# A change to a kernel

A Trainium2 kernel in raw Bass. Each change is traced through the code before it is run; then its result is given, and at the end why.

## The inputs

From the reference program:

~~~python
D_MODEL = 1024
BATCH = 1
SEQ = 1024
DEPTH = 1
D_MIX = D_MODEL
CONV_WIDTH = D_MIX // 2
CONV_K = 3
RWKV_WIDTH = D_MIX - CONV_WIDTH
RWKV_HEAD = 64
RWKV_HEADS = RWKV_WIDTH // RWKV_HEAD
LORA_DECAY = 64
LORA_ICLR = 64
LORA_GATE = 128
RWKV_COLS = 3 * RWKV_WIDTH + LORA_DECAY + LORA_ICLR + LORA_GATE
IN_COLS = 3 * CONV_WIDTH + RWKV_COLS
N_EXPERTS = 32
TOP_K = 4
D_FF = D_MODEL
SWIGLU_LIMIT = 7.0
SWIGLU_ALPHA = 1.702
EXPERT_BLOCK = 128
RMS_EPS = 1e-5
GN_EPS = 64e-5
kernel_name = "hybrid_shortconv_rwkv7_moe_block"
_drawn_inputs = setup_inputs
def setup_inputs(seed: int = 0) -> dict:
    key = jax.random.key(seed)
    ks = jax.random.split(key, 26)
    f32 = jnp.float32
    L, D, H, N = DEPTH, D_MODEL, RWKV_HEADS, RWKV_HEAD
    def nrm(k, shape, scale):
        return jax.random.normal(k, shape, f32) * scale
    return {
        "x": nrm(ks[0], (BATCH, SEQ, D), 1.0),
        "norm_mix_w": 1.0 + nrm(ks[1], (L, D), 0.02),
        "w_in": nrm(ks[2], (L, D, IN_COLS), D ** -0.5),
        "conv_w": nrm(ks[3], (L, CONV_K, CONV_WIDTH), CONV_K ** -0.5),
        "mu_shift": jax.random.uniform(ks[4], (L, RWKV_COLS), f32, 0.0, 1.0),
        "w0": jax.random.uniform(ks[5], (L, RWKV_WIDTH), f32, -6.0, 1.0),
        "w_decay_up": nrm(ks[6], (L, LORA_DECAY, RWKV_WIDTH), 0.1),
        "a0": nrm(ks[7], (L, RWKV_WIDTH), 0.3),
        "w_iclr_up": nrm(ks[8], (L, LORA_ICLR, RWKV_WIDTH), 0.1),
        "w_gate_up": nrm(ks[9], (L, LORA_GATE, RWKV_WIDTH), LORA_GATE ** -0.5),
        "k_k": 0.85 + nrm(ks[10], (L, RWKV_WIDTH), 0.05),
        "k_a": 1.0 + nrm(ks[11], (L, RWKV_WIDTH), 0.05),
        "r_k": nrm(ks[12], (L, H, N), 0.1),
        "ln_x_w": 1.0 + nrm(ks[13], (L, RWKV_WIDTH), 0.02),
        "ln_x_b": nrm(ks[14], (L, RWKV_WIDTH), 0.02),
        "w_out": nrm(ks[15], (L, D_MIX, D), D_MIX ** -0.5),
        "norm_ffn_w": 1.0 + nrm(ks[16], (L, D), 0.02),
        "router_w": nrm(ks[17], (L, D, N_EXPERTS), D ** -0.5),
        "router_b": nrm(ks[18], (L, N_EXPERTS), 0.01),
        "gu_w": nrm(ks[19], (L, N_EXPERTS, D, 2 * D_FF), D ** -0.5),
        "gu_b": nrm(ks[20], (L, N_EXPERTS, 2 * D_FF), 0.01),
        "dn_w": nrm(ks[21], (L, N_EXPERTS, D_FF, D), D_FF ** -0.5),
        "dn_b": nrm(ks[22], (L, N_EXPERTS, D), 0.01),
        "norm_final_w": 1.0 + nrm(ks[23], (D,), 0.02),
    }
def setup_inputs(seed=0):
    import zlib
    import numpy as np
    out = dict(_drawn_inputs(seed))
    spreads = {}
    factors = {'ln_x_b': 3.048, 'gu_b': 8.0, 'dn_b': 8.0, 'norm_final_w': 2.907}
    for name, (base, spread) in spreads.items():
        noise = np.random.default_rng([zlib.crc32(name.encode()), seed]).standard_normal(out[name].shape)
        drawn = base * np.exp(spread * noise) if base else spread * noise
        out[name] = __import__('jax').numpy.asarray(drawn.astype(out[name].dtype))
    for name, factor in factors.items():
        out[name] = (out[name] * factor).astype(out[name].dtype)
    return out
~~~

## The kernel

This version passes the check below. Parts that the changes do not touch are left out, as marked.

~~~python
import concourse.bass as bass
from concourse import mybir
from contextlib import ExitStack
import math
import numpy as np
FP = mybir.dt.float32
I32 = mybir.dt.int32
ALU = mybir.AluOpType
ACT = mybir.ActivationFunctionType
AX = mybir.AxisListType
P = 128
T = 1024
D = 1024
KT = D // P
TT = T // P
HALF = 512
# ... lines 17 to 23 left out
E = 32
TOPK = 4
F = 1024
C = 160
REST = C - P
SIZES = [P, 144, C]
PIECES = P // REST
PW = D // PIECES
ENTRY = 2 + 2 * PIECES
ROUNDS = -(-T // C)
LIST = ROUNDS * C
# ... lines 35 to 42 left out
NWM = 54
# ... lines 44 to 75 left out
class Chain:
    def __init__(self, eng, sem, base=0):
        self.eng, self.sem, self.base, self.n = eng, sem, base, 0
    def link(self, ins):
        self.n += 1
        ins.then_inc(self.sem, 1)
        self.eng.wait_ge(self.sem, self.base + self.n)
def build(nc, x, w_in_t, prm_d, lora_d, wgate_d, normw_d, w_out, router_w, router_b, gub_d, gu_w, dn_w,
          dn_b, consts_d, list0_d, entry_d, out, conv_d, bonus_d, xn_d, acc_d, list_d):
    ctx = ExitStack()
    with ctx:
        def sem(name):
            return ctx.enter_context(nc.semaphore(name))
        def sb(name, shape, dt=FP):
            return ctx.enter_context(nc.sbuf_tensor(name, shape, dt))
        arena = sb("arena", [P, 196 * 256])
        def at(kb, *shape):
            n = math.prod(shape)
            o = int(kb * 256)
            v = arena[:, o:o + n]
            if len(shape) == 2:
                v = v.rearrange("p (a b) -> p a b", b=shape[1])
            elif len(shape) == 3:
                v = v.rearrange("p (a b c) -> p a b c", b=shape[1], c=shape[2])
            elif len(shape) == 4:
                v = v.rearrange("p (a b c d) -> p a b c d", b=shape[1], c=shape[2], d=shape[3])
            return v
        ps = ctx.enter_context(nc.psum_tensor("ps", [P, 8, HALF], FP))
        cst = sb("cst", [P, K_MIX])
        prm = sb("prm_sb", [P, NPRM])
        omka = sb("omka", [P, RT])
        stat = sb("stat", [P, 3, TT])
        cL = sb("cL", [P, RT, NCH])
        ident = cst[:, K_ID:K_ID + P]
        ones2 = cst[:, K_ONES2:K_ONES2 + P]
        xs = at(0, TT, D)
        sqj = at(32, D)
# ... lines 113 to 118 left out
        xnT = at(96, KT, T)
        win = at(128, 3, KT * P)
# ... lines 121 to 142 left out
        centre = sb("centre", [P, P])
        woA, woB = at(80, RT, D), at(176, RT, D)
        h_sb = at(96, TT, D)
        xres = [at(64 + 4 * s, D) for s in range(2)]
        sqj2 = at(72, D)
        xn2 = [at(76, D), at(172, D)]
# ... lines 149 to 165 stand in the diff
        spare = sb("spare", [P, 1])
        gsum = sb("gsum", [P, TT])
        slot_f = sb("slot_f", [P, TOPK])
        slot_i = sb("slot_i", [P, TT, TOPK], I32)
        entry = sb("entry", [P, TT, TOPK, ENTRY], I32)
# ... lines 171 to 177 stand in the diff
        xg = at(48, D)
        xg2 = at(52, PW)
        xT = at(136, KT, C)
        actT = at(144, KT, C)
        dnb, dnb2 = at(152, D), at(156, PW)
        Yt = at(160, D)
        Y2 = at(164, PW)
        gub = at(168, E * 2 * KT)
        gub1 = at(170, E * 2 * KT)
        gt, lt, sgm = ([at(172 + 2 * k + s, C) for s in range(2)] for k in range(3))
        idx_g = sb("idx_g", [P, 2], I32)
        idx_g2 = sb("idx_g2", [P, 2], I32)
        idx_s = sb("idx_s", [P, 2], I32)
        idx_s2 = sb("idx_s2", [P, 2], I32)
        hf = at(0, TT, D)
        fin = at(32, TT, D)
        nw3 = at(186, D)
        sqj3 = at(68, D)
# ... lines 196 to 245 left out
        s_xz, s_sz = sem("xg_zero"), sem("sizes_ready")
# ... lines 247 to 258 left out
        s_hot, s_rank, s_rku, s_slot = sem("experts_chosen"), sem("ranks"), sem("ranks_used"), sem("slots")
# ... lines 260 to 262 left out
        s_wt = [sem(f"expert_w{u}") for u in range(6)]
        s_ig, s_gx, s_is, s_sc = (sem("gather_list_in"), sem("tokens_gathered"), sem("scatter_list_in"),
                                  sem("rows_scattered"))
        s_xt, s_xe, s_gu, s_gd, s_g1, s_gs, s_act = (sem("xT"), sem("xT_copied"), sem("gu"), sem("gu_read"), sem("glu"),
                                                     sem("glu_sigmoid"), sem("act_ready"))
        s_dn, s_db, s_yr, s_ye, s_l1 = sem("dn"), sem("dn_bias_in"), sem("y_rows"), sem("dn_read"), sem("lin")
        s_md = sem("experts_done")
        s_fi, s_o, s_out = sem("final_inputs"), sem("out_ready"), two("written")
        s_ai = sem("sums_written")
        CODE_SHIFT = 32
        MOE_SHIFT = 6
        SHARED = 4
        NR = 2 + 3 * RT
        def decay_products(i):
            return 8 * i - 2 if i else 0
        def iclr_products(i):
            return 8 * i + 2 if i else 2
        def norm_products(i):
            return 8 * i + 4
        def bonus_products(i):
            return 8 * i + 8 if i < RT - 1 else 8 * i + 6
        def weights_of(e, u):
            src = gu_w if u < 4 else dn_w
            o = u * HALF if u < 4 else (u - 4) * HALF
            return src[bass.ds(e, 1), :, o:o + HALF].rearrange("a (k p) n -> p (a k) n", p=P)
        def rounds(eng, body):
            body(0)
            eng.wait_ge(s_flag, 1)
            with eng.Fori(1, ROUNDS) as r:
                need = eng.value_load(flags[0:1, bass.ds(r, 1)], min_val=0, max_val=1)
                with eng.If(need > 0):
# ... lines 294 to 298 left out
        def _(sp):
# ... lines 300 to 313 left out
            with sp.Fori(1, RT) as i:
                for j in range(3):
                    sp.wait_ge(s_pcv, 6 * i + 2 * j - 4)
                    sp.dma_start(win[:, (NR + j) % 3, :],
                                 w_in_t[bass.ds(NR + 3 * i + j, 1)].rearrange("a p n -> (a p) n")
                                 ).then_inc(s_wcv[j], 16)
            sp.wait_ge(s_z, 2)
            def stage_bkv(c, s):
                sp.dma_start(BKc[s], BK[:, :, bass.ds(c, 1), :, :].rearrange("p r c k t -> p (r c) k t")
                             ).then_inc(s_st[s], 16)
                sp.dma_start(Vc[s], V[:, :, bass.ds(c * L, L)]).then_inc(s_st[s], 16)
            def stage_ar(c, s):
                sp.dma_start(ARc[s], AR[:, :, bass.ds(c, 1), :, :].rearrange("p r c k t -> p (r c) k t")
# ... lines 327 to 336 left out
            with sp.Fori(0, NCH // 2 - 1) as it:
# ... lines 338 to 353 left out
            for u in range(3):
                sp.dma_start(wslot[u], weights_of(0, u)).then_inc(s_wt[u], 16)
# ... lines 356 to 370 left out
            def bias_in(e):
                row = dn_b[e:e + 1, :] if isinstance(e, int) else dn_b[bass.ds(e, 1), :]
                sp.dma_start(dnb, row.to_broadcast([P, D])).then_inc(s_db, 16)
                for g in range(PIECES):
                    sp.dma_start(dnb2[g * REST:(g + 1) * REST, :],
                                 row[:, g * PW:(g + 1) * PW].to_broadcast([REST, PW])).then_inc(s_db, 16)
            sp.wait_ge(s_lg, TT)
            sp.dma_start(gub, gub_d).then_inc(s_mi, 16)
            bias_in(0)
            sp.dma_start(nw3, normw_d[1]).then_inc(s_fi, 16)
# ... lines 381 to 386 stand in the diff
                with sp.Fori(lo, E) as e:
                    for u in range(6):
                        n = r * E + e
                        if u < 4:
                            sp.wait_ge(s_gu, 8 * n + 2 * u - 6)
# ... lines 392 to 398 stand in the diff
            for g in range(GROUPS):
                lo, hi = g * GROUP, (g + 1) * GROUP
                sp.dma_start(hf[:, lo:hi, :], acc_d[lo * P:hi * P, :].rearrange("(t p) n -> p t n", p=P)
                             ).then_inc(s_x[g], 16)
            for t in range(TT):
                sp.wait_ge(s_o, t + 1)
                sp.dma_start(out[t * P:(t + 1) * P, :], fin[:, t, :]).then_inc(s_out[t % 2], 16)
            for k in range(2):
                sp.wait_ge(s_out[k], 16 * TT // 2)
        @block.gpsimd
# ... lines 409 to 415 stand in the diff
                pool.dma_start(bonus_d[i], bonus_st[:, i % 2, :]).then_inc(s_bo[i % 2], 16)
                if i == 0:
                    pool.dma_start(list_d, list0_d).then_inc(s_l0, 16)
            for k in range(2):
                pool.wait_ge(s_bo[k], 16 * RT // 2)
            with pool.Fori(0, RT) as i:
                pool.wait_ge(s_cd, 2 * i + 3)
                pool.dma_start(conv_d[bass.ds(i, 1)].rearrange("a p n -> (a p) n"), conv_st[:, 0, :]).then_inc(s_cvo, 16)
                pool.wait_ge(s_cvo, 16 * i + 16)
                pool.sem_inc(s_cvr, 1)
            pool.wait_ge(s_z, 2)
            bd1 = cst[:, K_M1T:K_M1T + L].unsqueeze(1).to_broadcast([P, RT, L])
            i2 = cst[:, K_ID2:K_ID2 + L].unsqueeze(1).to_broadcast([P, RT, L])
            with pool.Fori(0, NCH // 2) as it:
                for s in range(2):
# ... lines 431 to 433 left out
                    nc.gpsimd.tensor_tensor(TTst[s], TTst[s], i2, ALU.add).then_inc(s_tt0[s], 1)
# ... lines 435 to 446 left out
            for t in range(TT):
                pool.wait_ge(s_slot, t + 1)
                for k in range(TOPK):
                    pool.indirect_dma_start(list_d, bass.IndirectOffsetOnAxis(ap=slot_i[:, t, k:k + 1], axis=0),
                                            entry[:, t, k, :], None).then_inc(s_ls, 16)
            pool.wait_ge(s_ls, 16 * TT * TOPK)
# ... lines 453 to 455 left out
            def list_in(e, r, big, little, sem_in):
                o = e * LIST + r * C
                pool.dma_start(big[:, :], list_d[bass.ds(o, P), 0:2]).then_inc(sem_in, 16)
                pool.dma_start(little[:, :], list_d[bass.ds(o + P, REST), 2:ENTRY].rearrange("j (g c) -> g j c", c=2)
                               ).then_inc(sem_in, 16)
            def gather(e, r, m):
                pool.wait_ge(s_gx, 32 * m)
                pool.sem_inc(s_pool_apart, 1)
# ... lines 464 to 466 left out
                pool.sem_inc(s_pool_apart, 1)
                pool.indirect_dma_start(xg, None, xn_d, bass.IndirectOffsetOnAxis(ap=idx_g[:, 0:1], axis=0),
                                        bounds_check=T - 1, oob_is_err=False).then_inc(s_gx, 16)
                pool.indirect_dma_start(xg2, None, xn_pieces, bass.IndirectOffsetOnAxis(ap=idx_g2[:, 0:1], axis=0),
                                        bounds_check=PIECES * T - 1, oob_is_err=False).then_inc(s_gx, 16)
            def rows_out(e, r, free):
                n = r * E + e
                gather(e + 1, r, r * (E + 1) + e + 1)
                if not free:
                    pool.wait_ge(s_sc, 32 * n)
                    pool.sem_inc(s_scr, 1)
                list_in(e, r, idx_s, idx_s2, s_is)
                pool.wait_ge(s_is, 32 * n + 32)
                pool.wait_ge(s_yr, 3 * n + 3)
                pool.sem_inc(s_pool_apart, 1)
                pool.indirect_dma_start(acc_d, bass.IndirectOffsetOnAxis(ap=idx_s[:, 0:1], axis=0), Yt, None,
                                        compute_op=ALU.add).then_inc(s_sc, 16)
                pool.indirect_dma_start(acc_pieces, bass.IndirectOffsetOnAxis(ap=idx_s2[:, 0:1], axis=0), Y2, None,
                                        compute_op=ALU.add).then_inc(s_sc, 16)
            def expert_rows(r):
                gather(0, r, r * (E + 1))
                if isinstance(r, int):
                    pool.wait_ge(s_ai, 16 * TT)
                    rows_out(0, r, True)
                    with pool.Fori(1, E) as e:
                        rows_out(e, r, False)
                else:
                    with pool.Fori(0, E) as e:
# ... lines 495 to 498 left out
            pool.sem_inc(s_md, 1)
        @block.scalar
        def _(act):
# ... lines 502 to 504 left out
            def evacuate_act(t):
                act.wait_ge(s_tr, 2 * t + 1)
                for k in range(4):
                    last = nc.scalar.activation(xnT[:, k, t * P:(t + 1) * P],
                                                ps[:, 4 + 2 * (t % 2), k * P:(k + 1) * P], ACT.Copy,
                                                scale=prm[:, NWM + k:NWM + k + 1])
# ... lines 511 to 535 left out
            def norm_root(i):
                for h in range(2):
                    act.wait_ge(s_pm, norm_products(i) + h + 1)
                    nc.scalar.activation(W8[:, h * HALF:(h + 1) * HALF], ps[:, 6 + h, :], ACT.Sqrt).then_inc(s_nr, 1)
            for i in range(RT):
# ... lines 541 to 556 left out
                nc.scalar.activation(W3, W2, ACT.Exp, scale=-KAPPA).then_inc(s_ex, 1)
                nc.scalar.activation(W1, W1, ACT.Exp, scale=-KAPPA).then_inc(s_ex, 1)
                act.wait_ge(s_ex, 3 * i + 1)
                nc.scalar.activation(W2, W2, ACT.Exp, scale=KAPPA).then_inc(s_ex, 1)
# ... lines 561 to 566 left out
            with act.Fori(0, RT) as i:
                for h in range(2):
# ... lines 569 to 573 left out
                    nc.scalar.copy(ccs[:, h * HALF:(h + 1) * HALF], ps[:, ring_pair(NR) + h, :]).then_inc(s_ccp, 1)
            lo, hi = slice(0, N), slice(N, P)
            act.wait_ge(s_z, 2)
            with act.Fori(0, NCH // 2) as it:
# ... lines 578 to 605 left out
                for s in range(2):
# ... lines 607 to 610 left out
                    nc.scalar.copy(YF[:, :, bass.ds((2 * it + s) * L, L)],
                                   ps[:, 4 * s + 1, 0:RT * L].rearrange("p (r i) -> p r i", i=L)).then_inc(s_yc[s], 1)
            def square(i):
                for h in range(2):
                    act.wait_ge(s_cn, 2 * i + h + 1)
                    nc.scalar.activation(gn_sq[i % 2][:, h * HALF:(h + 1) * HALF], ps[:, 2 * (i % 2) + h, :],
                                         ACT.Square).then_inc(s_ysq, 1)
            square(0)
            for i in range(RT):
# ... lines 620 to 625 left out
                for h in range(2):
                    act.wait_ge(s_vp, 2 * i + h + 1)
                    nc.scalar.activation(gn_sd[i % 2][:, h * HALF:(h + 1) * HALF], ps[:, 4 + h, :], ACT.Ln,
                                         bias=gneps[:, :], scale=1.0 / N).then_inc(s_va, 1)
                act.wait_ge(s_va, 2 * i + 2)
                nc.scalar.activation(gn_sd[i % 2], gn_sd[i % 2], ACT.Exp, scale=-0.5).then_inc(s_sd, 1)
            for t in range(TT + 2):
# ... lines 633 to 638 left out
                if t >= 2:
                    u = t - 2
                    act.wait_ge(s_ex2, u + 1)
                    nc.scalar.activation(gates[:, u, :], gates[:, u, :], ACT.Exp, accum_out=gsum[:, u:u + 1]
# ... lines 643 to 652 left out
            gate, gate2 = idx_s[:, 1:2].bitcast(FP), idx_s2[:, 1:2].bitcast(FP)
            def copy_xT(m):
                for q in range(2):
                    act.wait_ge(s_xt, 3 * m + q + 1)
                    nc.scalar.copy(xT[:, 4 * q:4 * q + 4, 0:P], ps[:, 4 + q, :].rearrange("p (k c) -> p k c", c=P)
                                   ).then_inc(s_xe, 1)
                act.wait_ge(s_xt, 3 * m + 3)
                nc.scalar.copy(xT.rearrange("p (g k) c -> p k g c", k=2)[:, :, :, P:C],
                               ps[:, 7, 0:2 * P].rearrange("p (k g j) -> p k g j", k=2, g=PIECES)).then_inc(s_xe, 1)
            def expert_act(r):
                copy_xT(r * (E + 1))
                with act.Fori(0, E) as e:
                    n = r * E + e
                    for f in range(KT):
                        act.wait_ge(s_g1, 8 * n + f + 1)
# ... lines 668 to 679 stand in the diff
                    act.wait_ge(s_x[g], 32)
                    act.wait_ge(s_sq2, TT + t)
                    nc.scalar.activation(sqj3, hf[:, t, :], ACT.Square, accum_out=stat3[:, 0, t:t + 1]
                                         ).then_inc(s_sq2, 1)
                act.wait_ge(s_ms2, TT + g + 1)
                w = slice(g * GROUP, (g + 1) * GROUP)
                nc.scalar.activation(stat3[:, 1, w], stat3[:, 1, w], ACT.Sqrt).then_inc(s_rt2, 1)
        @block.vector
        def _(dve):
            ch = Chain(dve, s_dv)
            nwm = prm[:, NWM:NWM + KT]
            def evacuate_dve(t):
# ... lines 692 to 694 left out
                nc.vector.tensor_tensor(xnT[:, k:KT, t * P:(t + 1) * P], src[:, k:KT, :],
                                        nwm[:, k:KT].unsqueeze(2).to_broadcast([P, KT - k, P]), ALU.mult
                                        ).then_inc(s_tv, 1)
            dve.wait_ge(s_par, 2 * 16)
            for g in range(4):
                w = slice(2 * g, 2 * g + 2)
                dve.wait_ge(s_sq, 2 * g + 2)
                nc.vector.tensor_scalar(stat[:, 1, w], stat[:, 0, w], 1.0 / D, RMS_EPS, ALU.mult, ALU.add
                                        ).then_inc(s_ms, 1)
                dve.wait_ge(s_rt, g + 1)
                ch.link(nc.vector.reciprocal(stat[:, 2, w], stat[:, 1, w]))
# ... lines 706 to 715 left out
            ch.link(nc.vector.tensor_scalar(omka[:, :], prm[:, KAW:KAW + RT], -1.0, 1.0, ALU.mult, ALU.add))
            def shift(n, dst, wait=None):
# ... lines 718 to 721 left out
                ch.link(nc.vector.tensor_tensor(W6, past, now, ALU.subtract))
                mu = {0: 12, 1: 13}.get(n, (n - 2) % 3 * RT + (n - 2) // 3)
                nc.vector.scalar_tensor_tensor(out=dst, in0=W6, scalar=prm[:, MU + mu:MU + mu + 1], in1=now,
                                               op0=ALU.mult, op1=ALU.add).then_inc(s_pu, 1)
# ... lines 726 to 728 left out
            def bonus_product(i):
# ... lines 730 to 732 left out
                nc.vector.tensor_tensor(bonus_st[:, i % 2, 0:HALF], ps[:, 6, :], V[:, i, 0:HALF], ALU.mult)
                nc.vector.tensor_tensor(bonus_st[:, i % 2, HALF:T], ps[:, 7, :], V[:, i, HALF:T],
                                        ALU.mult).then_inc(s_bu, 1)
            for i in range(RT):
# ... lines 737 to 739 left out
                for c in range(NCH):
                    w = slice(c * L, (c + 1) * L)
                    last = nc.vector.tensor_tensor_scan(W2[:, w], W1[:, w], W1[:, w], 0.0, ALU.add, ALU.max)
                ch.link(last)
                nc.vector.tensor_tensor(W1, W2, W1, ALU.subtract).then_inc(s_cu, 1)
# ... lines 745 to 753 left out
                ch.link(nc.vector.tensor_scalar(W6, W4, prm[:, KAW + i:KAW + i + 1], omka[:, i:i + 1], ALU.mult, ALU.add))
                ch.link(nc.vector.tensor_tensor(q_k, q_k, W6, ALU.mult))
                dve.wait_ge(s_ex, 3 * i + 3)
                cv = [a.rearrange("p (c t) -> p c t", t=L) for a in (W4, q_k, W2, W1, W7)]
                lo, hi = slice(0, N), slice(N, P)
# ... lines 759 to 762 left out
                ch.link(nc.vector.tensor_scalar(W8, W8, 1e-12, None, ALU.max))
                ch.link(nc.vector.reciprocal(W8, W8))
                ch.link(nc.vector.tensor_tensor(W7, W7, W8, ALU.mult))
                ch.link(nc.vector.tensor_tensor(W4, W4, W7, ALU.mult))
# ... lines 767 to 774 left out
            with dve.Fori(0, RT) as i:
# ... lines 776 to 788 left out
                for h in range(2):
                    dve.wait_ge(s_pcv, 6 * i + 4 + h + 1)
                    dve.wait_ge(s_cvr, i + 1)
                    nc.vector.tensor_tensor(conv_st[:, 0, h * HALF:(h + 1) * HALF], t_cv[:, h * HALF:(h + 1) * HALF],
                                            ps[:, ring_pair(NR + 2) + h, :], ALU.mult).then_inc(s_cd, 1)
            dve.wait_ge(s_cd, 2 * RT + 1)
            dve.sem_inc(s_z, 2)
            lo, hi = slice(0, N), slice(N, P)
            nc.vector.memset(gneps[:, :], GN_EPS)
            nc.vector.scalar_tensor_tensor(out=centre[:, :], in0=ones2, scalar=-1.0 / N, in1=ident,
                                           op0=ALU.mult, op1=ALU.add).then_inc(s_ctr, 1)
            nc.vector.memset(St[0], 0.0).then_inc(s_zv, 1)
            dve.wait_ge(s_zv, 1)
            mg = cst[:, K_MG:K_MG + P].unsqueeze(1).to_broadcast([P, RT, P])
            m1 = cst[:, K_M1:K_M1 + L].unsqueeze(1).to_broadcast([P, RT, L])
            i2 = cst[:, K_ID2:K_ID2 + L].unsqueeze(1).to_broadcast([P, RT, L])
            with dve.Fori(0, NCH // 2) as it:
                cc = Chain(dve, s_cst, it * 2)
                for s in range(2):
# ... lines 808 to 811 left out
                    decay = cL[:, :, bass.ds(2 * it + s, 1)].unsqueeze(3).to_broadcast([P, RT, 1, 2 * L])
                    def scale_bk():
                        nc.vector.tensor_tensor(BKs[s].rearrange("p r k t -> p r (k t)").unsqueeze(2),
                                                BKc[s].rearrange("p r k t -> p r (k t)").unsqueeze(2),
# ... lines 816 to 826 left out
                    cc.link(nc.vector.tensor_tensor(Tst[s], MAt[s][:, 0], m1, ALU.mult))
                    nc.vector.tensor_tensor(Tst[s], Tst[s], i2, ALU.add).then_inc(s_t[s], 1)
                for l in range(len(LEVELS)):
                    me = cst[:, K_ME + l * L:K_ME + (l + 1) * L].unsqueeze(1).to_broadcast([P, RT, L])
# ... lines 831 to 835 left out
                    for s in range(2):
                        b = 4 * s
                        if l < 4:
                            dve.wait_ge(s_pe_f[s], 4 * it + l + 1)
                            dve.wait_ge(s_t[s], 5 * it + l + 1)
                            nc.vector.tensor_tensor(Tst[s], ps[:, b + 2, 0:RT * L].rearrange("p (r i) -> p r i", i=L),
                                                    Tst[s], ALU.add).then_inc(s_t[s], 1)
# ... lines 843 to 847 left out
                        nc.vector.tensor_tensor(TTst[s], ps[:, b + 1, 0:RT * L].rearrange("p (r i) -> p r i", i=L),
                                                TTst[s], ALU.add).then_inc(s_tt[s], 1)
                for s in range(2):
# ... lines 851 to 855 left out
                    decay = cL[:, :, bass.ds(2 * it + s, 1)].to_broadcast([P, RT, L])
# ... lines 857 to 867 left out
                    nc.vector.tensor_tensor(St[1 - s], ps[:, b + 3, 0:RT * L].rearrange("p (r i) -> p r i", i=L),
                                            Sc, ALU.add).then_inc(s_s[s], 1)
            dve.wait_ge(s_pi, 16 * (RT + 2))
            for i in range(RT):
                y = mixT[:, RT + i, :]
                dve.wait_ge(s_sd, i + 1)
                for h in range(2):
                    w = slice(h * HALF, (h + 1) * HALF)
# ... lines 876 to 879 left out
                dve.wait_ge(s_nm, i + 1)
                ch.link(nc.vector.scalar_tensor_tensor(out=y, in0=y, scalar=prm[:, LNB + i:LNB + i + 1],
                                                       in1=bonus_in[:, i, :], op0=ALU.add, op1=ALU.add))
                dve.wait_ge(s_gp, 2 * i + 2)
# ... lines 884 to 891 stand in the diff
                dve.wait_ge(s_op, 2 * t + 2)
                b = 2 * (t % 2)
                nc.vector.tensor_tensor(h_sb[:, t, 0:HALF], ps[:, b, :], xres[t % 2][:, 0:HALF], ALU.add)
                nc.vector.tensor_tensor(h_sb[:, t, HALF:D], ps[:, b + 1, :], xres[t % 2][:, HALF:D],
                                        ALU.add).then_inc(s_h, 1)
            def list_slots(u):
                one_hot = hot4[u % 2]
                dve.wait_ge(s_g4, u + 1)
                ch.link(nc.vector.reciprocal(gsum[:, u:u + 1], gsum[:, u:u + 1]))
                ch.link(nc.vector.tensor_scalar(gates[:, u, :], gates[:, u, :], gsum[:, u:u + 1], None, ALU.mult))
                nc.vector.tensor_copy(entry[:, u, :, :].rearrange("p k (c two) -> p k c two", two=2)[:, :, :, 1].bitcast(FP),
                                      gates[:, u, :].unsqueeze(2).to_broadcast([P, TOPK, PIECES + 1]))
# ... lines 904 to 910 stand in the diff
            for t in range(TT + 2):
                if t < TT:
                    residual(t)
                if t >= 2:
                    list_slots(t - 2)
                if t < TT:
                    dve.wait_ge(s_sq2, t + 1)
                    nc.vector.tensor_scalar(stat2[:, 1, t:t + 1], stat2[:, 0, t:t + 1], 1.0 / D, RMS_EPS,
                                            ALU.mult, ALU.add).then_inc(s_ms2, 1)
                    dve.wait_ge(s_rt2, t + 1)
                    ch.link(nc.vector.reciprocal(stat2[:, 2, t:t + 1], stat2[:, 1, t:t + 1]))
# ... lines 922 to 927 left out
                                                   in1=nw2, op0=ALU.mult, op1=ALU.mult).then_inc(s_xn2, 1)
                if 1 <= t <= TT:
                    u = t - 1
                    one_hot, chosen = hot4[u % 2], hots[u % 2]
# ... lines 932 to 961 stand in the diff
                with dve.Fori(0, E) as e:
                    n = r * E + e
                    for f in range(KT):
                        b = f % 2
                        dve.wait_ge(s_gu, 8 * n + f + 1)
                        nc.vector.tensor_scalar(gt[b], ps[:, b, 0:C], gub[:, bass.ds(e * 16 + 2 * f, 1)], LIMIT,
# ... lines 968 to 974 stand in the diff
                        dve.wait_ge(s_l1, 8 * n + f + 1)
# ... lines 976 to 987 stand in the diff
                w = slice(g * GROUP, (g + 1) * GROUP)
                dve.wait_ge(s_sq2, TT + (g + 1) * GROUP)
                nc.vector.tensor_scalar(stat3[:, 1, w], stat3[:, 0, w], 1.0 / D, RMS_EPS, ALU.mult, ALU.add
                                        ).then_inc(s_ms2, 1)
                dve.wait_ge(s_rt2, TT + g + 1)
                ch.link(nc.vector.reciprocal(stat3[:, 2, w], stat3[:, 1, w]))
# ... lines 994 to 997 left out
        def _(pe):
            for _ in range(CODE_SHIFT):
                pe.sem_inc(s_pe_apart, 1)
            def project(slot, bank, h):
                for kt in range(KT):
                    last = nc.tensor.matmul(ps[:, bank + h, :], win[:, slot, kt * P:(kt + 1) * P],
                                            xnT[:, kt, h * HALF:(h + 1) * HALF], start=kt == 0, stop=kt == KT - 1)
# ... lines 1005 to 1013 left out
            def bonus(i):
# ... lines 1015 to 1019 left out
                for h in range(2):
                    nc.tensor.matmul(ps[:, 6 + h, :], ones2, W8[:, h * HALF:(h + 1) * HALF],
# ... lines 1022 to 1049 left out
            def norm(i):
                pe.wait_ge(s_sk, i + 1)
                for h in range(2):
                    pe.wait_ge(s_sg, 4 * i + 2 + h + 1)
                    nc.tensor.matmul(ps[:, 6 + h, :], ones2, W8[:, h * HALF:(h + 1) * HALF],
                                     start=True, stop=True).then_inc(s_pm, 1)
            for i in range(RT):
# ... lines 1057 to 1059 left out
                for h in range(2):
                    if i:
                        pe.wait_ge(s_nr, 2 * i + h - 1)
                    nc.tensor.matmul(ps[:, 6 + h, :], lora[0:LORA, i * P:(i + 1) * P],
                                     tdwa[0:LORA, h * HALF:(h + 1) * HALF], start=True, stop=True).then_inc(s_pm, 1)
# ... lines 1065 to 1067 left out
                for h in range(2):
                    pe.wait_ge(s_sg, 4 * i + h + 1)
                    nc.tensor.matmul(ps[:, 6 + h, :], lora[LORA:P, i * P:(i + 1) * P],
                                     tdwa[LORA:P, h * HALF:(h + 1) * HALF], start=True, stop=True).then_inc(s_pm, 1)
# ... lines 1072 to 1096 left out
            with pe.Fori(0, NCH // 2) as it:
# ... lines 1098 to 1120 left out
                for l in range(len(LEVELS)):
                    for s in range(2):
                        b = 4 * s
                        if l == 0:
                            pe.wait_ge(s_bs, 2 * it + s + 1)
                            pe.wait_ge(s_ac, 2 * it + s + 1)
                            pe.sem_inc(s_pe_apart, 1)
# ... lines 1128 to 1137 left out
                        pe.sem_inc(s_pe_apart, 1)
# ... lines 1139 to 1142 left out
                    if l == 0:
                        for s in range(2):
                            b = 4 * s
                            pe.wait_ge(s_bc[s], 2 * it + 2)
                            pe.sem_inc(s_pe_apart, 1)
# ... lines 1148 to 1151 left out
                    for s in range(2):
# ... lines 1153 to 1158 left out
                        pe.sem_inc(s_pe_apart, 1)
# ... lines 1160 to 1168 left out
                for s in range(2):
# ... lines 1170 to 1172 left out
                    pe.sem_inc(s_pe_apart, 1)
# ... lines 1174 to 1180 left out
                for s in range(2):
# ... lines 1182 to 1188 left out
                    pe.sem_inc(s_pe_apart, 1)
# ... lines 1190 to 1211 left out
            def centred(i):
                if i >= 2:
                    pe.wait_ge(s_nm, i - 1)
                for h in range(2):
                    nc.tensor.matmul(ps[:, 2 * (i % 2) + h, :], centre[:, :], YF[:, i, h * HALF:(h + 1) * HALF],
# ... lines 1217 to 1219 left out
            def variance(i):
                for h in range(2):
# ... lines 1222 to 1224 left out
                    nc.tensor.matmul(ps[:, 4 + h, :], ones2, gn_sq[i % 2][:, h * HALF:(h + 1) * HALF],
                                     start=True, stop=True).then_inc(s_vp, 1)
            def gate_of(i):
                if i:
                    pe.wait_ge(s_mix, i)
                for h in range(2):
                    nc.tensor.matmul(ps[:, 6 + h, :], wgate[:, i * P:(i + 1) * P], sdg[:, h * HALF:(h + 1) * HALF],
# ... lines 1232 to 1241 left out
            def out_project(t, h):
                if t >= 2:
                    pe.wait_ge(s_h, t - 1)
                for k in range(2 * RT):
                    wo = (woA, woB)[k // RT]
                    last = nc.tensor.matmul(ps[:, 2 * (t % 2) + h, :], mixT[:, k, t * P:(t + 1) * P],
                                            wo[:, k % RT, h * HALF:(h + 1) * HALF], start=k == 0,
                                            stop=k == 2 * RT - 1)
                last.then_inc(s_op, 1)
            for t in range(TT + 2):
# ... lines 1252 to 1266 left out
                if 0 <= u < TT:
# ... lines 1268 to 1272 left out
                    for kt in range(KT):
                        last = nc.tensor.matmul(ps[:, 6, 0:E], xn2T[u % 2][:, kt, :], rw[:, kt, :],
                                                start=kt == 0, stop=kt == KT - 1)
                    last.then_inc(s_lg, 1)
                if t >= 2:
                    u = t - 2
                    pe.wait_ge(s_hot, u + 1)
                    if u:
                        pe.wait_ge(s_rku, u)
# ... lines 1282 to 1294 stand in the diff
                                pe.wait_ge(s_xe, 3 * m + (2 if kt == 0 and size == P else 3))
                            o = f % 2 * 2 * P + k
                            last = nc.tensor.matmul(ps[:, f % 2, k * C:k * C + size],
                                                    wslot[u][:, kt, o:o + 2 * P - 1:2], xT[:, kt, 0:size],
                                                    start=kt == 0, stop=kt == KT - 1, skip_group_check=f == KT - 1)
                    if f < KT - 1:
                        last.then_inc(s_gu, 1)
            def gate_up_end():
                for kt in range(KT - SHARED, KT):
                    last = nc.tensor.matmul(ps[:, 1, C:2 * C], wslot[3][:, kt, 2 * P + 1:4 * P:2], xT[:, kt, :],
                                            start=False, stop=kt == KT - 1, skip_group_check=True)
# ... lines 1306 to 1320 stand in the diff
                                                wslot[4 + g // 2][:, ft, g % 2 * PW:(g % 2 + 1) * PW],
                                                start=ft == 0, stop=ft == KT - 1, skip_group_check=True)
                last.then_inc(s_dn, 1)
            def transpose_tokens(m):
                pe.wait_ge(s_gx, 32 * m + 32)
                for kt in range(KT):
                    last = nc.tensor.transpose(ps[:, 4 + kt // 4, kt % 4 * P:(kt % 4 + 1) * P], xg[:, kt * P:(kt + 1) * P],
                                               ident)
                    if kt % 4 == 3:
                        last.then_inc(s_xt, 1)
                for k in range(2):
# ... lines 1332 to 1360 stand in the diff
IN_TILES = ([3072, 3200] + [1536 + k * 512 + i * P for i in range(4) for k in range(3)]
            + [[512, 1024, 0][k] + i * P for i in range(4) for k in range(3)])
def kernel(**a):
    import concourse.bacc as _bacc
# ... lines 1365 to 1375 left out
    w_in_t = np.stack([w_in[:, o:o + P].reshape(KT, P, P).transpose(1, 0, 2).reshape(P, KT * P) for o in IN_TILES])
    rep = lambda v: np.ascontiguousarray(np.broadcast_to(v, (P, v.shape[-1])))
    arrays = {
# ... lines 1379 to 1387 left out
        "gub": np.ascontiguousarray(a["gu_b"][0].reshape(E, KT, P, 2).transpose(2, 0, 1, 3).reshape(P, E * 2 * KT)),
# ... lines 1389 to 1392 left out
        "list0": entries(T + np.arange((E + 1) * LIST) % LIST % C),
        "entry0": np.repeat(entries(np.arange(TT)[None, :] * P + np.arange(P)[:, None])[:, :, None, :], TOPK, axis=2),
# ... lines 1395 to 1398 left out
    out = nc.dram_tensor("out", (T, D), FP, kind="ExternalOutput").ap()
    scratch = [("conv_s", (RT, P, T), FP), ("bonus_s", (RT, P, T), FP), ("xn_s", (T, D), FP),
               ("sum_s", (T + TRASH, D), FP), ("list_s", ((E + 1) * LIST, ENTRY), I32)]
# ... lines 1402 to 1405 left out
    return r.results[0]["out"].reshape(1, T, D)
~~~

## The check

Each version is built for the chip and then run in the instruction-level simulator with its race detector on. The run must end, and the outputs must be finite and agree with the reference within bounds. A version can fail by a data race, a semaphore race, a deadlock, NaN or inf, wrong values, a read of memory that it has not written, or a refusal by the build. The simulator fills memory that was never written with NaN and refuses most reads of bytes that still belong to an earlier tile.

## Change 1, to the kernel above

~~~diff
--- before.py
+++ after.py
@@ -149,17 +149,18 @@
         xn2T = [at(160 + 4 * s, KT, P) for s in range(2)]
         nw2 = at(168, D)
         rw = at(192, KT, E)
-        lg, hot, prod, rk = (at(193 + n * 0.125, E) for n in range(4))
+        lg, rk = at(193, E), at(193.125, E)
         hots = [at(193.5 + s * 0.125, E) for s in range(2)]
         prod4 = at(195, TOPK, E)
         hot4 = [at(194 + s * 0.5, TOPK, E) for s in range(2)]
         rb = at(193.875, E)
         cst2 = sb("cst2", [P, NCONST - K_MIX])
         tri, ones, iexp = (cst2[:, a - K_MIX:b - K_MIX] for a, b in ((K_TRI, K_ALL), (K_ALL, K_EXP), (K_EXP, NCONST)))
-        desc = sb("desc", [P, E])
         eoff = sb("eoff", [P, E])
         seen = sb("seen", [P, E])
-        topv = sb("topv", [P, TT, TOPK])
+        topv = sb("topv", [P, TT, 8])
+        topi = sb("topi", [P, 8], mybir.dt.uint32)
+        topf = sb("topf", [P, TOPK])
         gates = sb("gates", [P, TT, TOPK])
         small = sb("small", [P, 8])
         gneps = sb("gneps", [P, 1])
@@ -171,7 +172,7 @@
         flags = sb("flags", [P, 8], I32)
         size_f = at(194, ROUNDS, E)
         left = at(193.75, E)
-        size_i = sb("size_i", [P, ROUNDS * E], I32)
+        size_i = sb("size_i", [P, ROUNDS, E + 1], I32)
         stat2 = sb("stat2", [P, 3, TT])
         stat3 = sb("stat3", [P, 3, TT])
         wslot = [at(o, KT, HALF) for o in (0, 16, 32, 64, 80, 96)]
@@ -381,6 +382,7 @@
             sp.wait_ge(s_xw[0], 16 * TT // 2)
             sp.wait_ge(s_xw[1], 16 * TT // 2)
             sp.wait_ge(s_ai, 16 * TT)
+            sp.wait_ge(s_gx, 32)
             for u in (3, 4, 5):
                 sp.dma_start(wslot[u], weights_of(0, u)).then_inc(s_wt[u], 16)
             def expert_weights(lo, r):
@@ -392,7 +394,7 @@
                         else:
                             sp.wait_ge(s_dn, 3 * n)
                         sp.dma_start(wslot[u], weights_of(e, u)).then_inc(s_wt[u], 16)
-                    sp.wait_ge(s_ye, 3 * n + 3)
+                    sp.wait_ge(s_ye, 3 * n + 6)
                     bias_in(e)
             rounds(sp, lambda r: expert_weights(1 if isinstance(r, int) else 0, r))
             sp.wait_ge(s_md, 1)
@@ -409,7 +411,8 @@
         def _(pool):
             for ahead in (*s_y, *s_yc, *s_s, s_ccp, s_u, s_cd, s_cvr, s_scr):
                 pool.sem_inc(ahead, 1)
-            pool.sem_inc(s_ye, 3)
+            for ahead, by in ((s_ye, 6), (s_xe, 3), (s_gd, KT), (s_act, KT)):
+                pool.sem_inc(ahead, by)
             nc.gpsimd.memset(praw[:, :, 0:1], 0.0).then_inc(s_pz, 1)
             for i in range(RT):
                 pool.wait_ge(s_bu, i + 1)
@@ -668,12 +671,12 @@
                         nc.scalar.activation(sgm[f % 2], gt[f % 2], ACT.Sigmoid, scale=ALPHA).then_inc(s_gs, 1)
                     copy_xT(r * (E + 1) + e + 1)
                     act.wait_ge(s_is, 32 * n + 32)
-                    for h in range(2):
-                        act.wait_ge(s_ye, 3 * n + 4 + h)
-                        nc.scalar.activation(Yt[:, h * HALF:(h + 1) * HALF], Yt[:, h * HALF:(h + 1) * HALF], ACT.Copy,
-                                             scale=gate).then_inc(s_yr, 1)
-                    act.wait_ge(s_ye, 3 * n + 6)
+                    act.wait_ge(s_ye, 3 * n + 7)
+                    nc.scalar.activation(Yt[:, 0:HALF], Yt[:, 0:HALF], ACT.Copy, scale=gate).then_inc(s_yr, 1)
+                    act.wait_ge(s_ye, 3 * n + 8)
                     nc.scalar.activation(Y2, Y2, ACT.Copy, scale=gate2).then_inc(s_yr, 1)
+                    act.wait_ge(s_ye, 3 * n + 9)
+                    nc.scalar.activation(Yt[:, HALF:D], Yt[:, HALF:D], ACT.Copy, scale=gate).then_inc(s_yr, 1)
             rounds(act, expert_act)
             for g in range(GROUPS):
                 for t in range(g * GROUP, (g + 1) * GROUP):
@@ -884,8 +887,8 @@
                 nc.vector.tensor_tensor(y[:, 0:HALF], y[:, 0:HALF], ps[:, 6, :], ALU.mult)
                 nc.vector.tensor_tensor(y[:, HALF:T], y[:, HALF:T], ps[:, 7, :], ALU.mult).then_inc(s_mix, 1)
             dve.wait_ge(s_wo, 16 * (RT + 4))
-            ch.link(nc.vector.memset(seen[:, :], 0.0))
-            ch.link(nc.vector.tensor_scalar(desc[:, :], iexp, -1.0, float(E), ALU.mult, ALU.add))
+            nc.vector.memset(size_i[:, :, 0:1], 0)
+            nc.vector.tensor_scalar(seen[:, :], iexp, float(LIST), None, ALU.mult)
             ch.link(nc.vector.tensor_scalar(eoff[:, :], iexp, float(LIST), None, ALU.mult))
             def residual(t):
                 dve.wait_ge(s_xr[t % 2], 16 * (t // 2 + 1))
@@ -904,7 +907,6 @@
                 dve.wait_ge(s_rank, u + 1)
                 ch.link(nc.vector.tensor_tensor(rk, ps[:, 7, 0:E], seen[:, :], ALU.add))
                 nc.vector.tensor_tensor(seen[:, :], ps[:, 7, E:2 * E], seen[:, :], ALU.add).then_inc(s_rku, 1)
-                ch.link(nc.vector.tensor_tensor(rk, rk, eoff[:, :], ALU.add))
                 ch.link(nc.vector.tensor_tensor(prod4, one_hot, rk.unsqueeze(1).to_broadcast([P, TOPK, E]), ALU.mult))
                 ch.link(nc.vector.reduce_sum(slot_f[:, :], prod4, AX.X))
                 nc.vector.tensor_copy(slot_i[:, u, :], slot_f[:, :]).then_inc(s_slot, 1)
@@ -932,30 +934,25 @@
                     dve.wait_ge(s_lg, u + 1)
                     nc.vector.tensor_tensor(lg, ps[:, 6, 0:E], rb, ALU.add).then_inc(s_lgu, 1)
                     dve.wait_ge(s_lgu, u + 1)
-                    for k in range(TOPK):
-                        ch.link(nc.vector.reduce_max(topv[:, u, k:k + 1], lg, AX.X))
-                        ch.link(nc.vector.scalar_tensor_tensor(out=hot, in0=lg, scalar=topv[:, u, k:k + 1],
-                                                               in1=desc[:, :], op0=ALU.is_equal, op1=ALU.mult))
-                        ch.link(nc.vector.reduce_max(small[:, 0:1], hot, AX.X))
-                        ch.link(nc.vector.tensor_scalar(one_hot[:, k, :], desc[:, :], small[:, 0:1], None, ALU.is_equal))
-                        if k < TOPK - 1:
-                            ch.link(nc.vector.scalar_tensor_tensor(out=lg, in0=one_hot[:, k, :], scalar=-3e38, in1=lg,
-                                                                   op0=ALU.mult, op1=ALU.add))
-                    nc.vector.tensor_scalar(gates[:, u, :], topv[:, u, :], topv[:, u, 0:1], None, ALU.subtract
+                    ch.link(nc.vector.max(topv[:, u, :], lg))
+                    ch.link(nc.vector.max_index(topi[:, :], topv[:, u, :], lg))
+                    ch.link(nc.vector.tensor_copy(topf[:, :], topi[:, 0:TOPK]))
+                    ch.link(nc.vector.tensor_tensor(one_hot, iexp.unsqueeze(1).to_broadcast([P, TOPK, E]),
+                                                    topf[:, :].unsqueeze(2).to_broadcast([P, TOPK, E]), ALU.is_equal))
+                    nc.vector.reduce_sum(chosen, one_hot.rearrange("p k e -> p e k"), AX.X).then_inc(s_hot, 1)
+                    nc.vector.tensor_scalar(gates[:, u, :], topv[:, u, 0:TOPK], topv[:, u, 0:1], None, ALU.subtract
                                             ).then_inc(s_ex2, 1)
-                    ch.link(nc.vector.tensor_tensor(chosen, one_hot[:, 0, :], one_hot[:, 1, :], ALU.add))
-                    ch.link(nc.vector.tensor_tensor(prod, one_hot[:, 2, :], one_hot[:, 3, :], ALU.add))
-                    nc.vector.tensor_tensor(chosen, chosen, prod, ALU.add).then_inc(s_hot, 1)
+            ch.link(nc.vector.tensor_tensor(seen[:, :], seen[:, :], eoff[:, :], ALU.subtract))
             ch.link(nc.vector.reduce_max(small[:, 1:2], seen[:, :], AX.X))
             nc.vector.tensor_scalar(flags[:, :], iexp[:, 0:8], float(C), small[:, 1:2], ALU.mult, ALU.is_lt
                                     ).then_inc(s_flag, 1)
             for r in range(ROUNDS):
                 ch.link(nc.vector.tensor_scalar(left, seen[:, :], float(-r * C), None, ALU.add))
-                ch.link(nc.vector.tensor_scalar(size_f[:, r, :], left, float(SIZES[0]), None, ALU.is_gt))
+                ch.link(nc.vector.tensor_scalar(size_f[:, r, :], left, float(SIZES[0]), 1.0, ALU.is_gt, ALU.add))
                 for z in SIZES[1:-1]:
                     ch.link(nc.vector.scalar_tensor_tensor(out=size_f[:, r, :], in0=left, scalar=float(z),
                                                            in1=size_f[:, r, :], op0=ALU.is_gt, op1=ALU.add))
-            nc.vector.tensor_copy(size_i[:, :], size_f.rearrange("p r e -> p (r e)")).then_inc(s_sz, 1)
+            nc.vector.tensor_copy(size_i[:, :, 1:E + 1], size_f).then_inc(s_sz, 1)
             dve.wait_ge(s_mi, 4 * 16)
             ch.link(nc.vector.tensor_scalar(gub1, gub, 1.0, None, ALU.add))
             def expert_dve(r):
@@ -968,7 +965,7 @@
                                                 ALU.add, ALU.min).then_inc(s_g1, 1)
                         nc.vector.tensor_scalar(lt[b], ps[:, b, C:2 * C], gub1[:, bass.ds(e * 16 + 2 * f + 1, 1)],
                                                 LIMIT + 1, ALU.add, ALU.min).then_inc(s_gd, 1)
-                        dve.wait_ge(s_gd, 8 * n + f + 1)
+                        dve.wait_ge(s_gd, 8 * n + KT + f + 1)
                         dve.wait_ge(s_gs, 8 * n + f + 1)
                         nc.vector.scalar_tensor_tensor(out=lt[b], in0=lt[b], scalar=1 - LIMIT, in1=sgm[b],
                                                        op0=ALU.max, op1=ALU.mult).then_inc(s_l1, 1)
@@ -976,12 +973,12 @@
                         nc.vector.tensor_tensor(actT[:, f, :], lt[b], gt[b], ALU.mult).then_inc(s_act, 1)
                     dve.wait_ge(s_scr, n + 1)
                     dve.wait_ge(s_db, 16 * (PIECES + 1) * (n + 1))
-                    for h in range(2):
-                        w = slice(h * HALF, (h + 1) * HALF)
-                        dve.wait_ge(s_dn, 3 * n + h + 1)
-                        nc.vector.tensor_tensor(Yt[:, w], ps[:, 2 + h, :], dnb[:, w], ALU.add).then_inc(s_ye, 1)
+                    dve.wait_ge(s_dn, 3 * n + 1)
+                    nc.vector.tensor_tensor(Yt[:, 0:HALF], ps[:, 2, :], dnb[:, 0:HALF], ALU.add).then_inc(s_ye, 1)
+                    dve.wait_ge(s_dn, 3 * n + 2)
+                    nc.vector.tensor_tensor(Y2, ps[:, 6, 0:PW], dnb2, ALU.add).then_inc(s_ye, 1)
                     dve.wait_ge(s_dn, 3 * n + 3)
-                    nc.vector.tensor_tensor(Y2, ps[:, 6, 0:PW], dnb2, ALU.add).then_inc(s_ye, 1)
+                    nc.vector.tensor_tensor(Yt[:, HALF:D], ps[:, 3, :], dnb[:, HALF:D], ALU.add).then_inc(s_ye, 1)
             rounds(dve, expert_dve)
             dve.wait_ge(s_fi, 16)
             for g in range(GROUPS):
@@ -1282,13 +1279,13 @@
                     nc.tensor.matmul(ps[:, 7, 0:E], tri, hots[u % 2], start=True, stop=True)
                     nc.tensor.matmul(ps[:, 7, E:2 * E], ones, hots[u % 2], start=True, stop=True).then_inc(s_rank, 1)
             pe.wait_ge(s_rku, TT)
-            def gate_up(n, m, size):
-                for f in range(KT):
+            def gate_up(n, m, size, columns):
+                for f in columns:
                     u = f // 2
                     if f % 2 == 0:
                         pe.wait_ge(s_wt[u], 16 * n + 16)
                     if f >= 2:
-                        pe.wait_ge(s_gd, 8 * n + f - 1)
+                        pe.wait_ge(s_gd, 8 * n + KT + f - 1)
                     for k in range(2):
                         for kt in range(KT - SHARED if f == KT - 1 and k else KT):
                             if f == 0 and k == 0 and kt in (0, 4):
@@ -1306,15 +1303,15 @@
                 last.then_inc(s_gu, 1)
             def down_half(n, h):
                 pe.wait_ge(s_wt[4 + h], 16 * n + 16)
-                pe.wait_ge(s_ye, 3 * n + 1 + h)
+                pe.wait_ge(s_ye, 3 * n + 4 + 2 * h)
                 for ft in range(KT):
                     if h == 0 and ft in (0, KT - 1):
-                        pe.wait_ge(s_act, 8 * n + (KT if ft else KT - 1))
+                        pe.wait_ge(s_act, 8 * n + KT + (KT if ft else KT - 1))
                     last = nc.tensor.matmul(ps[:, 2 + h, :], actT[:, ft, 0:P], wslot[4 + h][:, ft, :],
                                             start=ft == 0, stop=ft == KT - 1)
                 last.then_inc(s_dn, 1)
             def down_rest(n):
-                pe.wait_ge(s_ye, 3 * n + 3)
+                pe.wait_ge(s_ye, 3 * n + 5)
                 for ft in range(KT):
                     for g in range(PIECES):
                         last = nc.tensor.matmul(ps[g * REST:(g + 1) * REST, 6, 0:PW], actT[:, ft, P:C],
@@ -1332,29 +1329,28 @@
                     last = nc.tensor.transpose(ps[:, 7, k * P:(k + 1) * P], xg2[:, k * P:(k + 1) * P], ident)
                 last.then_inc(s_xt, 1)
             def expert_pe(r):
-                pe.wait_ge(s_sz, 1)
-                transpose_tokens(r * (E + 1))
-                with pe.Fori(0, E) as e:
-                    n, m = r * E + e, r * (E + 1) + e
-                    need = pe.value_load(size_i[0:1, bass.ds(n, 1)], min_val=0, max_val=len(SIZES) - 1)
+                with pe.Fori(0, E + 1) as turn:
+                    n, m = r * E + turn - 1, r * (E + 1) + turn
+                    need = pe.value_load(size_i[0:1, r, bass.ds(turn, 1)] if isinstance(r, int) else
+                                         size_i[0:1, bass.ds(r, 1), bass.ds(turn, 1)], min_val=0, max_val=len(SIZES))
+                    for z in reversed(range(len(SIZES))):
+                        for columns in (range(0, KT // 2), range(KT // 2, KT)):
+                            with pe.If(need == z + 1):
+                                gate_up(n, m, SIZES[z], columns)
                     with pe.If(need > 0):
-                        with pe.If(need > 1):
-                            gate_up(n, m, SIZES[2])
-                        with pe.Else():
-                            gate_up(n, m, SIZES[1])
-                    with pe.Else():
-                        gate_up(n, m, SIZES[0])
-                    gate_up_end()
-                    down_half(n, 0)
-                    transpose_tokens(m + 1)
-                    down_half(n, 1)
-                    with pe.If(need > 0):
+                        gate_up_end()
+                        down_half(n, 0)
+                    transpose_tokens(m)
+                    with pe.If(need > 1):
                         down_rest(n)
-                    with pe.Else():
-                        pe.wait_ge(s_ye, 3 * n + 3)
+                    with pe.If(need == 1):
+                        pe.wait_ge(s_ye, 3 * n + 5)
                         nc.tensor.matmul(ps[0:REST, 6, 0:REST], actT[:, 0, P:C], ident[:, 0:REST], start=True, stop=True
                                          ).then_inc(s_dn, 1)
-                pe.wait_ge(s_xe, 3 * (r + 1) * (E + 1))
+                    with pe.If(need > 0):
+                        down_half(n, 1)
+                    pe.wait_ge(s_sz, 1)
+                pe.wait_ge(s_xe, 3 * (r + 1) * (E + 1) + 3)
             for _ in range(MOE_SHIFT):
                 pe.sem_inc(s_pe_apart, 1)
             rounds(pe, expert_pe)
~~~

### Trace

1. Hunks in order.
- Names: `hot`, `prod` and `desc` go; `rk` moves to 193.125; `topv` widens to [P, TT, 8]; `topi` and `topf` are new.
- `size_i` becomes [P, ROUNDS, E + 1].
- SP: an extra `s_gx` wait before `wslot` 3 to 5; the bias wait becomes `3 * n + 6`.
- Pool: initial increments `s_ye` 6 (was 3), `s_xe` 3, `s_gd` 8, `s_act` 8.
- ACT: scaling order is now Yt low half, Y2, Yt high half.
- DVE: `seen` starts at e*LIST; the `eoff` add goes; top-4 uses `max`/`max_index`; sizes become 1 to 3; the down reads are reordered.
- PE: gate_up takes `columns`; the expert loop becomes E + 1 turns with `n = turn - 1`; the `s_sz` wait moves to the end of the turn.

2. Arena bytes. `lg` is at 193 to 193.125 and `rk` at 193.125 to 193.25, both 128 B. `hots` start at 193.5, `left` at 193.75, `rb` at 193.875. ROUNDS = ceil(1024/160) = 7, so `size_f` takes 896 B from 194 to 194.875. That overlies `hot4`, whose last reader, `prod4`, is linked on DVE. Net growth outside the arena is 128 + 32 + 16 + 28 - 128 = 76 B. The total cannot be formed from the printed lines.

3. Top-k operands. `max` writes 8 values of the 32 in `lg`; it is linked. `max_index` reads them and writes 8 uint32 to `topi`; it is linked, and `lg` is no longer altered. `topf` takes 4 indices as floats, linked. Is `iexp` the plain index? The old `desc = E - iexp` and the flag test `iexp * C < max` fit 0..31. The comparison gives [P,4,32] from two broadcasts. `chosen` sums the `p e k` view over k, giving the 32 values that three adds gave before. Order is descending, so column 0 is still the maximum that gates subtract. Moving `s_hot` ahead of the gate subtraction is harmless, since `topv` is complete by then.

4. Reuse of `hots` and `hot4`. Tile u writes slot u%2 in iteration u+1. The next write of that slot is in iteration u+3, while `list_slots(u)` in u+2 has waited `s_rank` at u+1. PE has then finished reading `hots`.

5. Slots. `seen` starts at e*1120, so `rk = rank + seen` already holds what the `eoff` add supplied. The values stay below 33*1120 = 36960, exact in fp32. Is the unlinked first write of `seen` a same-engine stale read? The linked `eoff` instruction behind it is waited on, and Vector is strict FIFO, so its completion covers both predecessors. A later `seen` update is followed by linked `prod4` work before the next read. After the loop `seen - eoff` is linked, restoring the counts before `reduce_max` and `left`.

6. Sizes. `is_gt 128` plus 1, then plus `is_gt 144`, gives 1, 2 or 3. PE maps z + 1 to SIZES[z]: 128, 144, 160. The old 0, 1, 2 mapping was the same shifted. `max_val=3` fits. The copy fills columns 1..32, and turn runs 0..32, so no index leaves the row.

7. Does PE read `size_i` before it is written? Turn 0 of round 0 reads element 0, written by the DVE memset ahead of the linked `eoff`; PE has passed `pe.wait_ge(s_rku, TT)`, produced later on DVE. The concurrent final copy starts at element 1, so the bytes differ. Turn 1 reads element 1 after turn 0's closing `pe.wait_ge(s_sz, 1)`. Later rounds come after that too.

8. The removed early `s_sz` wait exposes `transpose_tokens(0)` on banks 4, 5 and 7. Bank 7 held the ranks; `s_rku >= TT` marks both DVE reads done. Banks 4 and 5 are not touched by printed router lines; the lines that may use them are left out. Gather 0 itself follows all `s_slot` values. Banks 0, 1, 2, 3 and 6 are first used in turn 1, after `s_sz`. ACT may now write `xT` (136 to 141) earlier, but no printed router buffer lies there.

9. `s_xe`, base 3. Turn 1: m = 1, gate_up waits 3*1+3 = 6, which is base 3 plus three copies of tokens 0. With size 128 the kt = 0 wait is 5, the two big copies; kt = 4 waits 6. Turn 17 waits 54 = 3 + 3*17. The round end waits 3*33+3 = 102, all 33 copies. So transposes m overwrite banks 4, 5, 7 only after copies m-1. ACT's overwrite of `xT` waits for `s_xt`, raised by transposes behind the gate/up matmuls, and PE matmuls complete in order.

10. `s_gd`, base 8. Turn 1, f = 2: waits 8+1 = 9, the first DVE read of bank 0. f = 7 waits 14, i.e. read f = 5. DVE's own wait is `8 * n + KT + f + 1`, matching. For f = 0 and 1 of the next expert, the down projection's `s_act` wait already implies every read. `s_act`, n = 0: 15, then 16; n = 31: 263, then 264. All are base plus `8 * n` plus seven or eight.

11. `s_ye`, base 6. For n = 0 PE waits 4, 5, 6: met at once, and the banks are clear after `s_sz`. For n = 1: bank 2 waits 7 (low-half read), bank 6 waits 8 (Y2 read), bank 3 waits 9 (high-half read). DVE produces in exactly that order. ACT for n = 0 waits 7, 8, 9 in that order. SP before refilling `dnb` for expert 1 waits 9, all three reads of expert 0.

12. `s_dn`. PE raises low half, rest or its stand-in, high half; DVE waits 3n+1, 3n+2, 3n+3 and reads banks 2, 6, 3. Both branches (`need > 1`, `need == 1`) raise exactly one. The last is now the high half, still behind every `actT` reader, so DVE's next `actT` write and SP's `3 * n` refill of both down slots are covered.

13. Is there a cycle? Turn e+1 transposes need gather e+1, issued at the start of `rows_out(e)`, after `rows_out(e-1)`, which needs `s_yr` of expert e-1, finished in turn e. ACT's copy for e+1 needs those transposes, then the scalings need down products that do not wait for that copy. In turn 0 only the transposes run. SP's `s_gx >= 32` depends on lists and zeroed `xg`, not on `wslot` 3 to 5; gather 1 is issued only past `32 * 1`, so only gather 0 meets that wait. No cycle appears.

14. Do the base increments miss another waiter? The three left-out lines in `gather` and those in 495 to 498 are unseen; every printed waiter of the four semaphores carries the base. They are issued by Pool at kernel start, beside the earlier `s_ye` increment.

15. Legality. `need == z + 1` and a `value_load` with two dynamic indices are new forms; the Trainium skill does not say. Nothing printed shows a refusal. DVE operands lie in SBUF, with one PSUM input at most.

16. Weighing: no fault follows from the printed lines. The riskiest new access is PE's turn-0 read of `size_i` with the transposes ahead of `s_sz`; `pe.wait_ge(s_rku, TT)` and the memset in column 0 close it. The remaining risk lies in builder handling of the new forms and in unseen waits. The forecast is a pass.

Verdict before the run: it passes the check (chance of passing: 83 in 100).

### Result

The version failed with a data race.

~~~text
RaceCondition: Single-core race (core 0)
READ(arena) without proper synchronization with prior op WRITE(arena) that updates expert_w5 to 16, but this READ only waited on expert_w5 >= 0. The prior op is SDMA packets on HWDGE queue of SP (qSPDynamicHW) engines 0,1,2,3,4,5,6,7,8,9,10,11,12,13,14,15 (#133 on engine 0).
Prior Instruction I-283 :  SP DMACopy out=[dt.float32@arena_set+24576:[[50176, 128], [512, 8], [1, 512]]] in=[dt.float32@dn_w_set+512:[[1024, 128], [131072, 8], [1, 512]]] queue=qSPDynamicHW mode=Copy oob_is_err=True cce_op=AluOpType.bypass single_packet=False ant_dge_precooked=True  update:S[expert_w5]+=16
Current Instruction I-5251 :  PE Matmult out=[dt.float32@ps_set+265216:[[4096, 32], [1, 256]]] in=[dt.float32@arena_set+24576:[[50176, 128], [1, 256]], dt.float32@arena_set+36992:[[50176, 128], [1, 32]]] start_tensor_calc=True stop_tensor_calc=False tile_size=(128, 32) tile_position=(0, 64) 
~~~

## Trying a fix

The message says that a PE matmul into partitions from 64, 32 wide, reads the arena while having waited only for `expert_w5 >= 0`; the SP load of `wslot[5]` raises that semaphore to 16. `down_rest` reads `wslot[4 + g // 2]`, so its pieces g = 2 and 3 read `wslot[5]`. The tile position (0, 64) is g = 2. Its only wait is on `s_ye`. `s_wt[5]` is awaited in `down_half(n, 1)`, which formerly ran before `down_rest`; the reordered turn in `expert_pe` puts it after. `down_half(n, 0)` covers only `s_wt[4]` and `actT`. A repair has to wait for `16 * n + 16` on `s_wt[5]` before those matmuls. Placing it in `down_rest` keeps the new order. The stand-in matmul reads no expert weights and needs nothing.

~~~diff
--- before.py
+++ after.py
@@ -1312,4 +1312,5 @@
                 last.then_inc(s_dn, 1)
             def down_rest(n):
+                pe.wait_ge(s_wt[5], 16 * n + 16)
                 pe.wait_ge(s_ye, 3 * n + 5)
                 for ft in range(KT):
~~~

`down_rest` now waits for the same count that `down_half(n, 1)` awaits afterwards, so all four pieces read landed weights. No count changes. SP issues that load after `s_dn >= 3 * n`, which belongs to earlier experts, so the earlier wait closes no cycle. The later wait stays needed where `down_rest` is skipped. The remaining risk is a fault that the early stop hid, in later experts or in the shifted base counts, whose printed arithmetic agrees. A pass is likely. Chance of passing: 86 in 100.

The patched version passed the check.

The run confirms that the wait in `down_rest` cures the race and that nothing hidden behind it fails; the patched version was not run on a chip. The whole change stays. Pieces 0 and 1, which need only slot 4, now also wait for slot 5. The forecast's "SP issues that load after `s_dn >= 3 * n`" fails for expert 0's load in round 0: it follows `s_xw`, `s_ai` and `s_gx`, which still closes no cycle.

## Why change 1 failed

The deciding rule is in the Trainium skill's page "DMA: Bandwidth & Descriptors": data is known to have landed only once the full completion increment has arrived. Before the change, `down_half(n, 1)` stood ahead of `down_rest(n)` in PE's program, so its wait protected both. For later experts, the previous high half proves only 16 * n. A chip is exposed too: a late load would give stale weights. Whether one is late in practice is not run.

The trace in hindsight. Step 12 is where the check was missing, though what it states about the counts and the overwrites holds. It noted "The last is now the high half, still behind every `actT` reader" and checked the swap only for overwrites and the `s_dn` count. It did not ask whether the weights had landed before `down_rest`, and no step listed that function's operands. Step 1 did not record that `down_rest` had moved ahead of `down_half(n, 1)`.

Step 16 was false in saying that no fault follows from the printed lines, and it named the wrong riskiest access; the `size_i` read it chose is closed. The recounted values for `s_xe`, `s_gd`, `s_act` and `s_ye` in steps 9 to 11 hold, and the patched version passes with them unchanged.

To carry over. When a change reorders two blocks on one engine, list every buffer the block moved earlier reads, and find, ahead of its new place, the wait that proves each one's last write complete, be it a load or another engine's result, since that wait may stand inside the block that now runs later.
